# A change to a kernel

A Trainium2 kernel in raw Bass. Each change is traced through the code before it is run; then its result is given, and at the end why.

## The inputs

From the reference program:

~~~python
D_MODEL = 1024
BATCH = 1
SEQ = 256
DEPTH = 2
HEAD_DIM = 64
D_FF = 2816
MACARON_WEIGHT = 0.5
NORM_EPS = 1e-6
QBLK = 128
GATHER_QBLK = 16
NEG_INF = -1e30
FORCE_SCORE = 1e9
REL_BUCKETS = 32
REL_MAX_DIST = 1024
A_SLOT = 0
C_SLOT = 8
D_SLOT = 16
REL_SLOTS = 24
A_HEADS = 8
A_KV_HEADS = 2
A_WINDOW = 128
B_HEADS = 8
MLA_Q_RANK = 256
MLA_KV_RANK = 128
MLA_NOPE = 64
MLA_ROPE = 32
MLA_V = 64
ROPE_THETA = 10000.0
C_HEADS = 8
C_KV_HEADS = 2
CMP_BLOCK = 32
CMP_STRIDE = 16
CMP_HIDDEN = 256
SEL_BLOCK = 64
SEL_TOPK = 8
NSA_WINDOW = 256
D_HEADS = 8
MOBA_BLOCK = 256
MOBA_TOPK = 3
AB_COLS = (A_HEADS * HEAD_DIM, A_KV_HEADS * HEAD_DIM, A_KV_HEADS * HEAD_DIM, MLA_Q_RANK, MLA_KV_RANK, MLA_ROPE)
CD_COLS = (C_HEADS * HEAD_DIM,) + (C_KV_HEADS * HEAD_DIM,) * 6 + (3 * C_HEADS,) + (D_HEADS * HEAD_DIM,) * 3
AB_OUT = A_HEADS * HEAD_DIM + B_HEADS * MLA_V
CD_OUT = C_HEADS * HEAD_DIM + D_HEADS * HEAD_DIM
kernel_name = 'hybrid_swa_mla_nsa_moba_macaron'
def setup_inputs(seed: int = 0) -> dict:
    key = jax.random.key(seed)
    keys = iter(jax.random.split(key, 64))
    def normal(shape, scale):
        return scale * jax.random.normal(next(keys), shape, jnp.float32)
    def dense(fan_in, fan_out):
        return normal((fan_in, fan_out), fan_in ** -0.5)
    def gain(n):
        return 1.0 + normal((n,), 0.05)
    def add_ffn(d, prefix):
        d[prefix + '_pre'] = gain(D_MODEL)
        d[prefix + '_post'] = gain(D_MODEL)
        d[prefix + '_wg'] = dense(D_MODEL, D_FF)
        d[prefix + '_wu'] = dense(D_MODEL, D_FF)
        d[prefix + '_wd'] = dense(D_FF, D_MODEL)
    d = {}
    d['x'] = normal((BATCH, SEQ, D_MODEL), 1.0)
    d['rel_bias_table'] = normal((REL_BUCKETS, REL_SLOTS), 0.3)
    add_ffn(d, 'l0_ffn1')
    d['l0_mix_pre'] = gain(D_MODEL)
    d['l0_mix_post'] = gain(D_MODEL)
    d['l0_w_in'] = dense(D_MODEL, sum(AB_COLS))
    d['l0_sinks'] = normal((A_HEADS,), 0.5)
    d['l0_mla_q_norm'] = gain(MLA_Q_RANK)
    d['l0_mla_w_uq'] = dense(MLA_Q_RANK, B_HEADS * (MLA_NOPE + MLA_ROPE))
    d['l0_mla_kv_norm'] = gain(MLA_KV_RANK)
    d['l0_mla_w_ukv'] = dense(MLA_KV_RANK, B_HEADS * (MLA_NOPE + MLA_V))
    d['l0_w_out'] = dense(AB_OUT, D_MODEL)
    add_ffn(d, 'l0_ffn2')
    add_ffn(d, 'l1_ffn1')
    d['l1_mix_pre'] = gain(D_MODEL)
    d['l1_mix_post'] = gain(D_MODEL)
    d['l1_w_in'] = dense(D_MODEL, sum(CD_COLS))
    d['l1_nsa_pe_k'] = normal((CMP_BLOCK, HEAD_DIM), 0.3)
    d['l1_nsa_pe_v'] = normal((CMP_BLOCK, HEAD_DIM), 0.3)
    d['l1_nsa_wk1'] = dense(CMP_BLOCK * HEAD_DIM, CMP_HIDDEN)
    d['l1_nsa_wk2'] = dense(CMP_HIDDEN, HEAD_DIM)
    d['l1_nsa_wv1'] = dense(CMP_BLOCK * HEAD_DIM, CMP_HIDDEN)
    d['l1_nsa_wv2'] = dense(CMP_HIDDEN, HEAD_DIM)
    d['l1_w_out'] = dense(CD_OUT, D_MODEL)
    add_ffn(d, 'l1_ffn2')
    return d
def setup_inputs(seed=0):
    import zlib
    import numpy as np
    out = dict(_drawn_inputs(seed))
    spreads = {}
    factors = {'l0_sinks': 7.022,
     'l0_ffn2_post': 3.419,
     'l1_ffn1_post': 3.712,
     'l1_nsa_pe_k': 5.097,
     'l1_ffn2_pre': 2.966,
     'l1_ffn2_post': 4.397,
     'l1_mix_post': 3.24}
    for name, (base, spread) in spreads.items():
        noise = np.random.default_rng([zlib.crc32(name.encode()), seed]).standard_normal(out[name].shape)
        drawn = base * np.exp(spread * noise) if base else spread * noise
        out[name] = jnp.asarray(drawn.astype(out[name].dtype))
    for name, factor in factors.items():
        out[name] = (out[name] * factor).astype(out[name].dtype)
    return out
~~~

## The kernel

This version passes the check below. Parts that the changes do not touch are left out, as marked.

~~~python
import math
from contextlib import ExitStack
import numpy as np
import concourse.bass as bass
from concourse import mybir
F32 = mybir.dt.float32
F32R = mybir.dt.float32r
ALU = mybir.AluOpType
ACT = mybir.ActivationFunctionType
AX = mybir.AxisListType.X
P = 128
PART = P // 2
SEQ = 256
TILES = SEQ // P
D = 1024
# ... lines 16 to 20 left out
HEADS = 8
# ... lines 22 to 24 left out
CMP_BLOCK, CMP_STRIDE, CMP_HID = 32, 16, 256
NCMP = (SEQ - CMP_BLOCK) // CMP_STRIDE + 1
CPAD = 16
# ... lines 28 to 37 left out
FC = FB // P
PEEL = 3
MAIN = KD * 512
DOWN = FC * D
# ... lines 42 to 53 left out
def trunk(nc, a, out):
# ... lines 55 to 86 left out
    for name, k in job_counts:
        job_base[name] = n
        n += k
    XT_GROUPS = ((0,), (1, 2), (3, 4), (5, 6, 7))
    TURNS = {name: i for i, name in enumerate(("norm1", "out0", "norm2", "norm3", "norm4", "out1", "norm5"))}
    proj_base = {"w_in0": 0, "w_in1": 2 * len(MIX0_BLOCKS)}
    rstd_base, n = {}, 0
    for name, k in [("pre0", 2), ("post0", 2), ("pre1", 2), ("lat", 4), ("post1", 2), ("pre2", 2), ("post2", 2),
                    ("pre3", 2), ("post3", 2), ("pre4", 2), ("post4", 2), ("pre5", 2), ("post5", 2)]:
        rstd_base[name] = n
        n += k
    n_rstd = n
    ss_of, n = {}, 0
    for name, r in rstd_base.items():
        for i in range(4 if name == "lat" else 2):
            ss_of[r + i] = n
            n += 2 if name.startswith("post") else 1
    n_ss = n
    OUT = {"w_in0": [4, 8, 10], "up": [12, 16], "w_in1": [20, 22, 28, 30, 32, 34]}
    ATT = {"swa": 0, "mla": 1, "slc": 2, "win": 3, "moba": 4}
    UNITS = TILES * HEADS
    LAST_BASE = 2 * UNITS
    LAST_STEPS = ([(("slc", 0, hh), ("win", 0, hh)) for hh in range(HEADS)] + [(("slc", 1, hh),) for hh in range(HEADS)] +
                  [((name, t, hh),) for hh in range(HEADS) for name, t in (("win", 1), ("moba", 0))] +
                  [(("moba", 1, hh),) for hh in range(HEADS)])
    ALL_STEPS = LAST_BASE + len(LAST_STEPS)
    OUT_AT = {("swa", 0): 1, ("swa", 1): 2, ("mla", 0): 3, ("mla", 1): 4, ("cmp", 0): 5, ("cmp", 1): 6, ("slc", 0): 7,
              ("win", 0): 8, ("slc", 1): 9, ("win", 1): 10, ("moba", 0): 11, ("moba", 1): 12}
    HEAD_BANK = {("swa", 0): 6, ("swa", 1): 7, ("mla", 0): 6, ("mla", 1): 7, ("cmp", 0): 6, ("cmp", 1): 7, ("slc", 0): 6,
                 ("win", 0): 7, ("slc", 1): 1, ("win", 1): 7, ("moba", 0): 6, ("moba", 1): 1}
    FREED_BY = {("mla", 0): ("swa", 0), ("mla", 1): ("swa", 1), ("slc", 0): ("cmp", 0), ("win", 0): ("cmp", 1),
                ("win", 1): ("win", 0), ("moba", 0): ("slc", 0), ("moba", 1): ("slc", 1)}
    LAG_T, LAG_V = 3, 5
    AHEAD = {"swa": 4, "slc": 5}
    with ExitStack() as ctx:
        def sb(name, shape, dt=F32):
            return ctx.enter_context(nc.sbuf_tensor(name, shape, dt))
        def sem(name):
            return ctx.enter_context(nc.semaphore(name))
        ps = ctx.enter_context(nc.psum_tensor("ps", [P, 8, 512], F32))
        with nc.sbuf_tensor("lead", [P, 2 * HEADS * SEQ + MAIN], F32) as lead:
            pass
        bias = sb("bias", [P, 2 * HEADS, SEQ])
        raw = sb("raw", [P, 2, MAIN])
        w_hi = sb("w_hi", [P, 2, MAIN], F32R)
        w_lo = sb("w_lo", [P, 2, MAIN], F32R)
        with nc.sbuf_tensor("mix_k", [P, 2 * DOWN], F32R) as mix_k:
            pass
        raw_down = sb("raw_down", [P, DOWN])
        down_hi = sb("down_hi", [P, DOWN], F32R)
        down_lo = sb("down_lo", [P, DOWN], F32R)
        x = sb("x", [P, TILES, D])
        with nc.sbuf_tensor("moba_k", [P, TILES, D], F32R) as moba_k:
            pass
        xn = sb("xn", [P, TILES, D])
        xt_hi = sb("xt_hi", [P, KD, SEQ], F32R)
        xt_lo = sb("xt_lo", [P, KD, SEQ], F32R)
        gpost = sb("gpost", [P, D])
        h = sb("h", [P, TILES, FB])
        ht_hi = sb("ht_hi", [P, FC, SEQ], F32R)
        ht_lo = sb("ht_lo", [P, FC, SEQ], F32R)
        with nc.sbuf_tensor("end_hi", [P, DOWN], F32R) as end_hi, nc.sbuf_tensor("end_lo", [P, DOWN], F32R) as end_lo, \
                nc.sbuf_tensor("end_ht", [P, 2, FC, SEQ], F32R) as end_ht:
            pass
        heads = sb("heads", [P, 2 * DOWN])
        logit = sb("logit", [P, 3, SEQ])
        probt = sb("probt", [P, 3, SEQ])
        ident = sb("ident", [P, P])
        causal = sb("causal", [P, SEQ])
        cmp_off = sb("cmp_off", [P, TILES, CPAD])
        cmp_ok = sb("cmp_ok", [P, TILES, CPAD])
        small = sb("small", [P, S_COLS])
        half = sb("half", [P, 1])
        spare = sb("spare", [P, 1])
        sumsq = sb("sumsq", [P, n_ss])
        meansq = sb("meansq", [P, n_rstd])
        rstd = sb("rstd", [P, n_rstd])
        low = sb("low", [P, len(ATT) * UNITS])
        total = sb("total", [P, len(ATT) * UNITS])
        share = sb("share", [P, len(ATT) * UNITS])
        cmp_low = sb("cmp_low", [P, TILES, HEADS])
        cmp_sum = sb("cmp_sum", [P, TILES, HEADS])
        neg_sinks = sb("neg_sinks", [P, HEADS])
        sink_exp = sb("sink_exp", [P, UNITS])
        gate = sb("gate", [P, TILES, 3 * HEADS])
        hid = sb("hid", [P, 2, 2 * NCMP])
        rows_dram = nc.dram_tensor("bias_rows", [SLOTS, ROW], F32, kind="Internal").ap()
        qk = heads[:, 0:10 * SEQ].rearrange("p (s c) -> p s c", s=10)
        val = heads[:, 10 * SEQ:14 * SEQ].rearrange("p (t c) -> p t c", t=TILES)
        val2 = heads[:, 14 * SEQ:16 * SEQ].rearrange("p (t a c) -> p t a c", t=TILES, a=2)
        raw_end = xn[:, :, :].rearrange("p t c -> p (t c)")
        end_ht_hi, end_ht_lo = end_ht[:, 0, :, :], end_ht[:, 1, :, :]
        gcol = small[:, 0:G_COLS]
        w2v = small[:, S_W2V:S_W2K].rearrange("p (k d) -> p k d", k=2)
        w2k = small[:, S_W2K:S_ROPE].rearrange("p (k a d) -> p k a d", k=2, a=2)
        rope_cs = small[:, S_ROPE:S_SINKS].rearrange("p (t c) -> p t c", t=TILES)
        sinks = small[:, S_SINKS:S_COLS]
        zeros = nc.const_aps.tensor(0.0, (P, P), F32)
        first = lead[:, 2 * HEADS * SEQ + MAIN - KD - KD * (SEQ + 512):]
        first_gain = first[:, 0:KD]
        first_chunks = first[:, KD:].rearrange("p (k c) -> p k c", k=KD)
        first_xt = first_chunks[:, :, 0:SEQ]
        stage = xn
        bias_rows = logit[0:SLOTS, :, :].rearrange("p t c -> p (t c)")[:, 0:ROW]
        attn = raw_down[:, :].rearrange("p (t c) -> p t c", t=TILES)
        latent = val2[:, :, :, :].rearrange("p t a c -> p t (a c)")[:, :, 0:MLA_KV + ROPE]
        stack_q = end_hi[:, :].rearrange("p (s c) -> p s c", s=HEADS)
        stack_k = end_lo[:, 0:4 * SEQ].rearrange("p (low g c) -> p low g c", low=2, g=2)
        mla_qt = bias[:, HEADS:2 * HEADS, :]
        mla_kt = qk
        lat_hi = down_hi[:, 0:3 * SEQ].rearrange("p (k t) -> p k t", k=3)
        lat_lo = down_lo[:, 0:3 * SEQ].rearrange("p (k t) -> p k t", k=3)
        hid_rows = gpost[:, 0:512].rearrange("p (a b j c) -> p a b j c", a=2, b=2, j=4)
# ... lines 200 to 203 left out
        def both_keys(low_part, g, width):
            sel, win = sel_keys[:, low_part, g, 0:width], win_keys[:, low_part, g, 0:width]
            return bass.AP(tensor=sel.tensor, offset=sel.offset,
                           ap=[list(sel.ap[0]), [win.offset - sel.offset, 2], list(sel.ap[1])])
        moba_q = down_lo[:, :].rearrange("p (s c) -> p s c", s=HEADS)
        def moba_slots(i, par):
            lows = (down_hi[:, 1024 + 512 * par:1536 + 512 * par].rearrange("p (k c) -> p k c", k=2) if i == 0 else
                    (ht_hi, ht_lo)[par][:, :, :])
            return (moba_q[:, 4 * par + 2 * i:4 * par + 2 * i + 2, :],
                    moba_k[:, par, 512 * i:512 * i + 512].rearrange("p (k c) -> p k c", k=2), lows)
        def moba_keys(hh):
            _, hi, lo = moba_slots(hh // 4, hh % 2)
            return hi[:, hh % 4 // 2, :], lo[:, hh % 4 // 2, :]
        kcmp = end_ht[:, 0, 0, 0:4 * CPAD].rearrange("p (g low c) -> p g low c", g=2, low=2)
        kcmp_zero = end_ht[:, 0, 0, 0:4 * CPAD].bitcast(F32)
        hid_cols = probt[:, 0:2, :].rearrange("p a b -> p (a b)").rearrange("p (a b j c) -> p a b j c", a=2, b=2, j=4)
        mla_q = xn[:, :, 0:HEADS * MLA_K].rearrange("p t (h c) -> p t h c", h=HEADS)
        zk = logit[:, :, :].rearrange("p a b -> p (a b)")[:, 0:480].rearrange("p (m g c) -> p m g c", m=16, g=2)
        zv = heads[:, 8 * SEQ:8 * SEQ + 480].rearrange("p (m g c) -> p m g c", m=16, g=2)
        vcmp = h[:, :, :].rearrange("p g (a d) -> p g a d", a=4)
        branches = [flat.rearrange("p (h d) -> p h d", h=HEADS)
                    for flat in (h[:, :, :].rearrange("p t c -> p (t c)"), heads[:, 8 * SEQ:10 * SEQ])]
        hid_weights = bias[:, :, :].rearrange("p s c -> p (s c)").rearrange("p (m c) -> p m c", c=CMP_HID)
        def bias_of_slot(slot, keys):
            first = bias[:, slot, keys - 1:keys]
            return bass.AP(tensor=first.tensor, offset=first.offset, ap=[list(first.ap[0]), [-1, keys]])
        def latent_unit(u):
            return ATT["mla"] * UNITS <= u < (ATT["mla"] + 1) * UNITS
        def parts_of(u):
            if u < LAST_BASE:
                return ((("swa", "mla")[u // UNITS], u % UNITS // HEADS, u % HEADS),)
            return LAST_STEPS[u - LAST_BASE]
        def width_of(u):
            return sum(P * (t + 1) for _, t, _ in parts_of(u))
        def cols_of(u):
            at = 0
            for name, t, hh in parts_of(u):
                yield name, t, hh, slice(at, at + P * (t + 1)), column(name, t, hh)
                at += P * (t + 1)
        def column(name, t, hh):
            return UNITS * ATT[name] + HEADS * t + hh
        def units_by(u):
            return sum(len(parts_of(v)) for v in range(u + 1))
        def last_step(name, t):
            return max(u for u in range(ALL_STEPS) if (name, t, HEADS - 1) in parts_of(u))
        def own_bank(u):
            if u < UNITS * ATT["mla"]:
                return u % 6
            if latent_unit(u):
                return (1, 3, 4, 5, 2, 0)[(u - UNITS * ATT["mla"]) % 6]
            return (4, 5, 2, 0, 3)[(u - LAST_BASE) % 5]
        def score_bank(u):
            return ps[:, own_bank(u), SEQ:2 * SEQ]
# ... lines 257 to 263 stand in the diff
        def copied(u):
            mine = copied_by_act(u)
            return (pt_by_act if mine else pt_copied), sum(copied_by_act(v) == mine for v in range(u + 1))
# ... lines 267 to 273 stand in the diff
        first_hi, first_lo = sem("first_hi"), sem("first_lo")
        gate_landed, gate_hi = sem("gate_landed"), sem("gate_hi")
        small_landed, rows_landed = sem("small_landed"), sem("rows_landed")
        main_landed = [sem("main_landed0"), sem("main_landed1")]
        late_landed = [sem("late_landed0"), sem("late_landed1")]
        down_landed, end_landed = sem("down_landed"), sem("end_landed")
        gpost_landed = sem("gpost_landed")
        rows_stored, first_bias_landed, bias_landed = sem("rows_stored"), sem("first_bias_landed"), sem("bias_landed")
        main_hi, main_lo = sem("main_hi"), sem("main_lo")
        d_hi, d_lo = sem("d_hi"), sem("d_lo")
        end_ready, end_h, end_l = sem("end_ready"), sem("end_h"), sem("end_l")
        const_step, table_loaded = sem("const_step"), sem("table_loaded")
        ss_ready, ms_ready, rstd_ready = sem("ss_ready"), sem("ms_ready"), sem("rstd_ready")
        y_ready = sem("y_ready")
        y_scaled, x_new = sem("y_scaled"), sem("x_new")
        xt_ready, xt_h, xt_done = sem("xt_ready"), sem("xt_h"), sem("xt_done")
        t_ready, t_hi, t_done = sem("t_ready"), sem("t_hi"), sem("t_done")
        gu_ready, silu_done, h_ready = sem("gu_ready"), sem("silu_done"), sem("h_ready")
        ht_ready, ht_h, ht_l = sem("ht_ready"), sem("ht_h"), sem("ht_l")
        down_used = sem("down_used")
        rows_step = sem("rows_step")
        proj_ready, proj_out = sem("proj_ready"), sem("proj_out")
        up_ready, up_q_out, kv_out = sem("up_ready"), sem("up_q_out"), sem("kv_out")
        mla_turned, mla_q_done, mla_q_by_act = sem("mla_turned"), sem("mla_q_done"), sem("mla_q_by_act")
        lat_scaled, rope_turned, rope_out, rope_spread = sem("lat_scaled"), sem("rope_turned"), sem("rope_out"), sem("rope_spread")
        rope_step = sem("rope_step")
        scores_ready, logits_ready, probs_ready = sem("scores_ready"), sem("logits_ready"), sem("probs_ready")
        pt_ready, pt_copied, pt_by_act = sem("pt_ready"), sem("pt_copied"), sem("pt_by_act")
        pv_ready, head_out, share_step = sem("pv_ready"), sem("head_out"), sem("share_step")
        branch_added = sem("branch_added")
        sink_added, sink_done = sem("sink_added"), sem("sink_done")
        hid_landed = sem("hid_landed")
        hid_ready, hid_done, hid_turned = sem("hid_ready"), sem("hid_done"), sem("hid_turned")
        hid_summed, hid_low = sem("hid_summed"), sem("hid_low")
        hid_spread, hid_zero = sem("hid_spread"), sem("hid_zero")
        cmp_kv_ready, cmp_kv_done, vcmp_zero = sem("cmp_kv_ready"), sem("cmp_kv_done"), sem("vcmp_zero")
        cmp_s_ready, cmp_step, cmp_e, cmp_p_ready = sem("cmp_s_ready"), sem("cmp_step"), sem("cmp_e"), sem("cmp_p_ready")
        stack_hi, keys_doubled = sem("stack_hi"), sem("keys_doubled")
        mix_hi, mix_doubled, kcmp_hi = sem("mix_hi"), sem("mix_doubled"), sem("kcmp_hi")
        moba_hi, moba_doubled, moba_zeroed = sem("moba_hi"), sem("moba_doubled"), sem("moba_zeroed")
        neg_sinks_ready = sem("neg_sinks_ready")
        cmp_t_ready, cmp_t_done, cmp_o_ready = sem("cmp_t_ready"), sem("cmp_t_done"), sem("cmp_o_ready")
        gate_exp, gate_done = sem("gate_exp"), sem("gate_done")
        stored = sem("stored")
        block = ctx.enter_context(nc.Block())
        scale_a = -HEAD ** -0.5
        N_CONST = 9
        ROPE_K, ROPE_Q = 6, 18
        def main_view(buf, n, k, width):
            return buf[:, n % 2, k * 512:k * 512 + width]
        def wait_block_used(eng, n, g=lambda c, k: c):
            if n < 0:
                return
# ... lines 327 to 427 left out
        def _(sp):
# ... lines 429 to 443 left out
            def load_constants():
                sp.dma_start(bias_rows, a["bias_rows"]).then_inc(rows_landed, 16)
                sp.dma_start(small[:, :], a["small"]).then_inc(small_landed, 16)
                sp.dma_start(gpost[:, :], bass.AP(tensor=a[f"{STAGES[0]}_post"].tensor, offset=0, ap=[[0, P], [1, D]]))\
# ... lines 448 to 543 left out
        def _(pool):
# ... lines 545 to 550 left out
            step(pool.affine_select(out=ident[:, :], in_=ident[:, :], compare_op=ALU.not_equal, fill=1.0,
                                    base=0, pattern=[[-1, P]], channel_multiplier=1))
# ... lines 553 to 556 left out
            step(pool.affine_select(out=causal[:, P:SEQ], in_=causal[:, P:SEQ], compare_op=ALU.is_ge, fill=BIG,
                                    base=0, pattern=[[-1, P]], channel_multiplier=1))
            for m, fill in ((cmp_off, BIG), (cmp_ok, 0.0)):
                step(pool.affine_select(out=m[:, :, :], in_=m[:, :, :], compare_op=ALU.is_ge, fill=fill,
                                        base=1 - CMP_BLOCK, pattern=[[P, TILES], [-CMP_STRIDE, CPAD]],
# ... lines 562 to 623 left out
            for r in range(n_rstd):
# ... lines 625 to 645 left out
                if r == rstd_base["post4"]:
                    pool.wait_ge(rstd_ready, r)
                    pool.wait_ge(x_new, 4 * 4)
                    pool.memset(gpost[:, 0:512], 0.0).then_inc(hid_zero, 1)
# ... lines 650 to 672 left out
                if r == last_r:
                    pass
# ... lines 675 to 685 left out
        def _(act):
# ... lines 687 to 696 left out
            def load_gpost(s):
                act.dma_start(gpost[:, :], bass.AP(tensor=a[f"{s}_post"].tensor, offset=0, ap=[[0, P], [1, D]]))\
# ... lines 699 to 720 left out
            def turned_hi(name, t, gain=None, groups=range(len(XT_GROUPS))):
                base = TURNS[name]
                for i in groups:
                    group = XT_GROUPS[i]
                    act.wait_ge(xt_ready, 8 * base + 4 * t + i + 1)
# ... lines 726 to 807 left out
                    if isinstance(jc, int) and jc == FBLOCKS - 1:
                        act.wait_ge(end_landed, 16 * (u + 1))
                        act.activation(down_part(end_hi, part), down_part(raw_end, part), ACT.Copy).then_inc(d_hi, 1)
                        return
                    if part == 0:
                        act.wait_ge(down_landed, g(16 * (u * (FBLOCKS - 1) + jc + 1), 16))
                    act.activation(down_part(down_hi, part), down_part(raw_down, part), ACT.Copy).then_inc(d_hi, 1)
                def behind(jc, g):
                    turned_h(jc, g)
                    for part in range(2):
                        down_rows(jc, part, g)
                def step(jc, g, which=(0, 1)):
                    if jc >= 1:
                        behind(jc - 1, g)
                    silu(jc, 0, g)
                    if both_first(u, jc):
                        silu(jc, 1, g)
                    split_main(n0 + jc + 1, g, which)
                    if not both_first(u, jc):
                        silu(jc, 1, g)
                def fixed(c, k):
                    return c
                def first_step():
                    silu(0, 0, fixed)
                    silu(0, 1, fixed)
                    split_first(1, 4)
                    split_first(1, 5)
                if u == 0:
                    first_step()
                else:
                    step(0, fixed, which=(1,))
                step(1, fixed)
                with act.Fori(0, (FBLOCKS - PEEL) // 2) as i:
                    for q in range(2):
                        step(2 + q, lambda c, k, i=i: c + (2 * k if k != 32 else 32) * i)
                behind(FBLOCKS - 2, fixed)
                silu(FBLOCKS - 1, 0, fixed)
                for part in range(2):
                    down_rows(FBLOCKS - 1, part, fixed)
                turned_end(0)
                if n0 + FBLOCKS < total_blocks:
                    split_main(n0 + FBLOCKS)
                silu(FBLOCKS - 1, 1, fixed)
                join(s_no, lambda: turned_end(1))
            def project_out(j0, s_no, copies, tiles=range(TILES)):
                for t in tiles:
                    r = rstd_base[f"pre{s_no}"] + t
                    act.wait_ge(rstd_ready, r + 1)
                    act.wait_ge(proj_ready, j0 + t + 1)
                    for dst, src in copies(t):
                        act.activation(dst, src, ACT.Copy, scale=rstd[:, r:r + 1]).then_inc(proj_out, 1)
            def copy(u):
# ... lines 860 to 866 stand in the diff
                    act.wait_ge(logits_ready, units_by(u - 1) + i + 1)
                    act.activation(prob_slot(u)[:, keys], prob_slot(u)[:, keys], ACT.Exp,
                                   bias=low[:, at:at + 1], scale=-1.0, accum_out=total[:, at:at + 1]).then_inc(probs_ready, 1)
            def exps_ahead(name, ns=None):
                for n in ns or range(AHEAD[name]):
                    exp(UNITS * ATT[name] + n)
            def exps(name, count=UNITS, aside={}, copies=0):
                base = UNITS * ATT[name]
                ahead = AHEAD.get(name, 0)
                for u in range(base + copies, base + ahead - 2):
                    if copied_by_act(u):
                        copy(u)
                for u in range(base + ahead, base + count):
                    n = u % UNITS
                    t = n // HEADS
                    exp(u)
                    if u - base in aside:
                        aside[u - base]()
                    if u - base >= 2 and copied_by_act(u - 2):
                        copy(u - 2)
                    if u < UNITS and n % HEADS == HEADS - 1:
                        act.wait_ge(sink_added, t + 1)
                        cols = slice(HEADS * t, HEADS * (t + 1))
                        act.activation(sink_exp[:, cols], sink_exp[:, cols], ACT.Exp).then_inc(sink_done, 1)
            first_norm()
            ffn(0, 0)
            n0 = first_block["l0_mix"]
            j0 = proj_base["w_in0"]
            split_main(n0 + 1, which=(1,))
            project_out(j0, 1, lambda t: [(stage[:, t, 0:256], ps[:, 4 + t, 0:256]),
                                          (latent[:, t, :], ps[:, 4 + t, 256:416])])
            act.wait_ge(proj_out, OUT["w_in0"][0])
            lat, lat_r = ss_of[rstd_base["lat"]], rstd_base["lat"]
            for r, (src, width) in enumerate([(stage[:, 0, 0:256], MLA_Q), (stage[:, 1, 0:256], MLA_Q),
                                              (latent[:, 0, 0:MLA_KV], MLA_KV), (latent[:, 1, 0:MLA_KV], MLA_KV)]):
                act.activation(h[:, r % 2, 0:width], src, ACT.Square, accum_out=sumsq[:, lat + r:lat + r + 1])\
                   .then_inc(ss_ready, 1)
                if r == 1:
                    act.wait_ge(ss_ready, lat + 2)
            split_main(n0 + 2)
            project_out(j0 + 2, 1, lambda t: [(stage[:, t, 640:768], ps[:, 2 + t, 0:P]),
                                              (stage[:, t, 768:1024], ps[:, 2 + t, P:3 * P])])
            split_main(n0 + 3)
            for t in range(TILES):
                act.wait_ge(rstd_ready, lat_r + 3 + t)
                kv_latent = latent[:, t, 0:MLA_KV]
                act.activation(kv_latent, kv_latent, ACT.Copy, scale=rstd[:, lat_r + 2 + t:lat_r + 3 + t]).then_inc(lat_scaled, 1)
            act.wait_ge(t_ready, job_base["ka"] + 1)
            for g in range(2):
                rows = slice(64 * g, 64 * g + 64)
                act.activation(stack_k[rows, 0, g, :], t_bank(job_base["ka"])[rows, :], ACT.Copy).then_inc(stack_hi, 1)
            for k in range(3):
# ... lines 919 to 927 left out
            queries = lambda t: [(stage[:, t, 256:640], ps[:, t, 0:384])]
# ... lines 929 to 954 left out
            exps("mla", aside={8: lambda: latent_values(1)})
            turned_hi("out0", 0)
            act.wait_ge(pv_ready, 2 * UNITS)
# ... lines 958 to 968 left out
            project_out(j0, 4, lambda t: [(stage[:, t, 512:896], ps[:, 4 + t, 0:384]),
                                          (val2[:, t, 0, :], ps[:, 4 + t, 384:512])])
            project_out(j0 + 2, 4, lambda t: [(stage[:, t, 0:512], ps[:, 2 + t, :])], tiles=(0,))
# ... lines 972 to 978 left out
            project_out(j0 + 2, 4, lambda t: [(stage[:, t, 0:512], ps[:, 2 + t, :])], tiles=(1,))
# ... lines 980 to 982 left out
            window_and_gates = lambda t: [(stage[:, t, 896:1024], ps[:, 4 + t, 0:P]),
# ... lines 984 to 998 left out
            project_out(j0 + 6, 4, lambda t: [(stage[:, t, 0:512], ps[:, 2 + t, :])], tiles=(0,))
            split_late(n0 + 4)
            project_out(j0 + 6, 4, lambda t: [(stage[:, t, 0:512], ps[:, 2 + t, :])], tiles=(1,))
# ... lines 1002 to 1005 left out
            project_out(j0 + 8, 4, lambda t: [(stage[:, t, 512:1024], ps[:, 4 + t, :])], tiles=(0,))
# ... lines 1007 to 1020 left out
            project_out(j0 + 8, 4, lambda t: [(stage[:, t, 512:1024], ps[:, 4 + t, :])], tiles=(1,))
# ... lines 1022 to 1027 left out
            copy(LAST_BASE)
            project_out(j0 + 10, 4, lambda t: [(val[:, t, :], ps[:, 2 - t, :])], tiles=(1,))
            exps("slc", ALL_STEPS - LAST_BASE, copies=1)
            turned_hi("out1", 0)
            act.wait_ge(pv_ready, ALL_STEPS)
# ... lines 1033 to 1037 left out
        def _(pe):
# ... lines 1039 to 1058 left out
            def turn_half(name, at, i):
                turn_two(job_base[name] + i, lambda t, k: stage[:, t, at + (2 * i + k) * P:at + (2 * i + k + 1) * P])
# ... lines 1061 to 1214 left out
            def attention(parts, base, count, turned=None, aside={}):
                def scores(u):
                    names = [name for name, _, _ in parts_of(u)]
                    name, t, hh = parts_of(u)[0]
                    if latent_unit(u) and (u - base) % 2 == 0 and u - base < HEADS:
                        pe.wait_ge(*((mla_q_done, 1), (mla_q_done, 2), (mla_q_by_act, 1), (mla_q_done, 3))[(u - base) // 2])
                        if u == base:
                            pe.wait_ge(kv_out, 2)
                            pe.wait_ge(rope_spread, 1)
                    if u == UNITS * ATT["mla"] + 3:
                        pe.wait_ge(proj_out, OUT["up"][0] + 2)
                    if u == UNITS * ATT["mla"] + 4:
                        pe.wait_ge(proj_out, OUT["up"][0] + 3)
                    _, q_of, k_of, _ = parts[name]
                    depth = 6 if u < LAST_BASE else 5
                    if u - base >= depth:
# ... lines 1231 to 1237 left out
                    if u == LAST_BASE + 2:
                        pe.wait_ge(proj_out, OUT["w_in1"][5] - 1)
                    if u == LAST_BASE + 3:
                        pe.wait_ge(cmp_t_done, 1)
                    if u == LAST_BASE + 4:
                        pe.wait_ge(t_done, job_base["qd"] + 1)
                    if u == LAST_BASE:
# ... lines 1245 to 1264 left out
                def values(u):
                    pe.wait_ge(*copied(u))
                    for name, t, hh, cols, _ in cols_of(u):
                        if hh == 0 and (name, t) in FREED_BY:
                            pe.wait_ge(head_out, OUT_AT[FREED_BY[name, t]])
                        if (name, t, hh) == ("mla", 0, 0):
                            pe.wait_ge(mla_q_done, 3)
                        if (name, t, hh) == ("mla", 1, 0):
# ... lines 1273 to 1283 left out
                    ins.then_inc(pv_ready, 1)
                ahead = AHEAD.get(parts_of(base)[0][0], 0)
                def first_scores(ns=range(ahead)):
                    for n in ns:
                        scores(base + n)
                def first_turns():
                    for n in range(LAG_T, ahead):
                        turn_probs(base + n - LAG_T)
                def run():
                    if by_pairs(base):
# ... lines 1294 to 1298 left out
                def pair(n):
                    turned_ahead = max(ahead - LAG_T, 0)
                    for v in (n - 1, n):
                        if ahead <= v < count:
                            scores(base + v)
                    for v in (n - 4, n - 3):
                        if turned_ahead <= v < count:
                            turn_probs(base + v)
                    if turned and n == count + LAG_V:
                        turn_first_rows()
                    for v in (n - 7, n - 6):
                        if 0 <= v < count:
                            values(base + v)
# ... lines 1312 to 1314 left out
                def turn_first_rows():
                    pe.wait_ge(logits_ready, units_by(base + count - 1))
                    for v in range(base + count - (6 if base < LAST_BASE else 5), base + count - 3):
                        pe.wait_ge(*copied(v))
                    pe.wait_ge(head_out, OUT_AT[parts_of(base + count - 1)[0][0], 0])
# ... lines 1320 to 1322 left out
                def step(n):
                    if n < count:
                        scores(base + n)
                    if n in aside:
                        aside[n]()
                    if LAG_T <= n < count + LAG_T:
                        turn_probs(base + n - LAG_T)
                    if turned and n == count + LAG_T - 1:
                        turn_first_rows()
                    if n >= LAG_V and (n - LAG_V) % 2 == 1:
                        values(base + n - LAG_V - 1)
                        values(base + n - LAG_V)
# ... lines 1335 to 1354 left out
            def turn_k_and_latents():
                def latents(t, k):
                    if k < 2:
                        return stage[:, t, k * P:(k + 1) * P]
# ... lines 1359 to 1361 left out
                turn_pairs("ka", lambda t, k: stage[:, t, 768:768 + P], 1)
                turn_pairs("lat", latents, 3)
            def turn_queries(t):
                pe.wait_ge(proj_out, OUT["w_in0"][2] - 1 + t)
                job = job_base["qa"] + t
                turn(job, [(t_bank_four(job)[:, k, :], stage[:, t, 256 + k * P:256 + (k + 1) * P]) for k in range(4)])
            project(n0 + 2, 4, 384, 0, between=turn_k_and_latents, beside={4: lambda: turn_queries(0)})
            first_swa, turn_first_swa, run_swa = attention({"swa": ("swa", lambda hh: stack_q[:, hh, :], lambda hh: (stack_k[:, 0, hh // 4, :], stack_k[:, 1, hh // 4, :]),
                                                    lambda kt, hh: stage[:, kt, 896 + HEAD * (hh // 4):896 + HEAD * (hh // 4) + HEAD])},
                                           0, UNITS, aside={UNITS + 1: lambda: turn_rope_keys()})
# ... lines 1372 to 1397 left out
            for u in range(UNITS - 3, UNITS):
                pe.wait_ge(*copied(u))
            pe.wait_ge(logits_ready, UNITS)
# ... lines 1401 to 1433 left out
            _, _, run_mla = attention({"mla": ("mla", lambda hh: mla_qt[0:MLA_K, hh, :], lambda hh: (mla_kt[0:MLA_K, hh, :],),
                                            lambda kt, hh: val[:, kt, hh * HEAD:(hh + 1) * HEAD])}, UNITS, UNITS,
                                   turned="out0", aside=mla_aside)
            run_mla()
            w_out("out0", n0 + 4, 1, OUT_AT["mla", 1])
# ... lines 1439 to 1443 left out
            def turn_compressed_inputs():
                pe.wait_ge(proj_out, OUT["w_in1"][0])
                turn_pairs("kvk", lambda t, k: stage[:, t, 512:512 + P], 1)
                turn_pairs("ks", lambda t, k: stage[:, t, 768:768 + P], 1)
                turn_pairs("kvv", lambda t, k: stage[:, t, 512 + P:512 + 2 * P], 1)
# ... lines 1449 to 1468 left out
            def turn_window_keys_and_hidden():
                pe.wait_ge(proj_out, OUT["w_in1"][2])
                turn_pairs("kw", lambda t, k: stage[:, t, 896:1024], 1)
# ... lines 1472 to 1510 left out
            def compressed_values(t):
                pe.wait_ge(t_done, job_base["kd"] + t + 1)
                pe.wait_ge(cmp_t_done, 1)
                for g in range(2):
                    ins = mm(ps[:, 6 + t, g * 256:(g + 1) * 256], probt[:, t, g * P:(g + 1) * P],
                             vcmp[:, g, :, :].rearrange("p a d -> p (a d)"), True, True)
                ins.then_inc(cmp_o_ready, 1)
            first_last, turn_first_probs, run_last = attention({
# ... lines 1519 to 1524 left out
                LAST_BASE, ALL_STEPS - LAST_BASE, turned="out1")
# ... lines 1526 to 1534 left out
        def _(dve):
# ... lines 1536 to 1569 left out
            def y_scale(s_no, t, parts=range(2)):
# ... lines 1571 to 1574 left out
                for part in parts:
                    cols = slice(part * 512, part * 512 + 512)
                    dve.wait_ge(ss_ready, ss_of[r + t] + part + 1)
                    dve.scalar_tensor_tensor(xn[:, t, cols], ps[:, 2 * t + part, :], weight, gpost[:, cols],
# ... lines 1579 to 1648 left out
                def step(jc, g, which=(0, 1)):
                    if jc >= 1:
                        behind(jc - 1, g)
                    mul(jc, 0, g)
                    if both_first(u, jc):
                        mul(jc, 1, g)
                    split_main(n0 + jc + 1, g(2 * (n0 + jc + 1) + 1, 2), which)
                    if not both_first(u, jc):
                        mul(jc, 1, g)
                    turn_h(jc, g)
                def fixed(c, k):
                    return c
                def first_step():
                    mul(0, 0, fixed)
                    mul(0, 1, fixed)
                    split_first(1, 4)
                    split_first(1, 5)
                if u == 0:
                    first_step()
                else:
                    step(0, fixed, which=(1,))
                step(1, fixed)
                with dve.Fori(0, (FBLOCKS - PEEL) // 2) as i:
                    for q in range(2):
                        step(2 + q, lambda c, k, i=i: c + 2 * k * i)
                behind(FBLOCKS - 2, fixed)
                mul(FBLOCKS - 1, 0, fixed)
                for part in range(2):
                    down_rows(FBLOCKS - 1, part, fixed)
                turned_end(0)
                if n0 + FBLOCKS < total_blocks:
                    split_main(n0 + FBLOCKS)
                mul(FBLOCKS - 1, 1, fixed)
                join(s_no, lambda: turned_end(1))
            def link(ins):
                shares[0] += 1
                ins.then_inc(share_step, 1)
                dve.wait_ge(share_step, shares[0])
            def attention(parts, base, count, sums, outputs, turned=None, aside={}):
                def logits(u):
                    dve.wait_ge(scores_ready, u + 1)
                    if u >= 6:
                        dve.wait_ge(pt_ready, u - 5)
                    for name, _, hh, keys, at in cols_of(u):
                        first = neg_sinks[:, hh:hh + 1] if name == "swa" else 3.0e38
                        dve.tensor_tensor_reduce(prob_slot(u)[:, keys], score_bank(u)[:, keys],
                                                 parts[name](hh, keys.stop - keys.start), 1.0, first, ALU.add, ALU.min,
                                                 low[:, at:at + 1]).then_inc(logits_ready, 1)
                    if u < UNITS and u % HEADS == HEADS - 1:
                        dve.wait_ge(logits_ready, u + 1)
                        cols = slice(u + 1 - HEADS, u + 1)
                        dve.tensor_tensor(sink_exp[:, cols], low[:, cols], sinks[:, :], ALU.add).then_inc(sink_added, 1)
                def copy(u):
# ... lines 1702 to 1708 stand in the diff
                    for n in ns:
                        logits(base + n)
                def first_copies():
                    for n in range(LAG_T, ahead):
                        if not copied_by_act(base + n - LAG_T):
                            copy(base + n - LAG_T)
                def run():
                    for n in range(ahead, count + LAG_V + 1):
                        step(n)
                def turned_copy(n):
# ... lines 1719 to 1729 stand in the diff
                        turned_lo(turned, 0)
                    if n - LAG_V in outputs:
                        outputs[n - LAG_V]()
                return first_logits, first_copies, run
            def head_bank(name, t):
                return ps[:, HEAD_BANK[name, t], :].rearrange("p (h d) -> p h d", h=HEADS)
            def columns(name, t):
                return slice(column(name, t, 0), column(name, t, HEADS))
            def shares_of(name, t, extra=False, gate_no=None):
                cols = columns(name, t)
                dve.wait_ge(probs_ready, units_by(last_step(name, t)))
                source = total[:, cols]
                if extra:
                    dve.wait_ge(sink_done, t + 1)
                    link(dve.tensor_tensor(share[:, cols], source, sink_exp[:, HEADS * t:HEADS * (t + 1)], ALU.add))
                    source = share[:, cols]
                link(dve.reciprocal(share[:, cols], source))
                if gate_no is not None:
                    link(dve.tensor_tensor(share[:, cols], share[:, cols],
                                           gate[:, t, HEADS * gate_no:HEADS * (gate_no + 1)], ALU.mult))
            def shares_of_both(t):
                dve.wait_ge(probs_ready, units_by(last_step("win", t)))
                both = slice(column("slc", 0, 0), column("moba", 0, 0))
                shares_at, totals_at = (buf[:, both].rearrange("p (b t h) -> p t b h", b=2, t=TILES)[:, t, :, :]
                                        for buf in (share, total))
                link(dve.reciprocal(shares_at, totals_at))
                link(dve.tensor_tensor(shares_at, shares_at, gate[:, t, HEADS:3 * HEADS].rearrange("p (b h) -> p b h", b=2),
                                       ALU.mult))
            def shares_of_next():
                dve.wait_ge(probs_ready, units_by(last_step("moba", 0)))
                both, gated = slice(column("win", 1, 0), column("moba", 0, HEADS)), columns("win", 1)
                link(dve.reciprocal(share[:, both], total[:, both]))
                link(dve.tensor_tensor(share[:, gated], share[:, gated], gate[:, 1, 2 * HEADS:3 * HEADS], ALU.mult))
            def scale(name, t, col):
                dve.wait_ge(pv_ready, last_step(name, t) + 1)
                dst = attn[:, t, col:col + 512].rearrange("p (h d) -> p h d", h=HEADS)
                dve.tensor_tensor(dst, head_bank(name, t), spread(share[:, columns(name, t)], [P, HEADS, HEAD]),
                                  ALU.mult).then_inc(head_out, 1)
            def scale_branch(i, name, t):
                dve.wait_ge(pv_ready, last_step(name, t) + 1)
                if i >= 2:
                    dve.wait_ge(branch_added, i - 1)
                dve.tensor_tensor(branches[i % 2], head_bank(name, t), spread(share[:, columns(name, t)], [P, HEADS, HEAD]),
                                  ALU.mult).then_inc(head_out, 1)
            for i in range(len(FIRST_PIECES[0])):
                for k in range(first_start(0, i), first_start(0, i) + FIRST_PIECES[0][i]):
                    if k < BY_DVE:
                        dve.wait_ge(gate_landed if k == 0 else first_landed[0][k], 16)
                        dve.tensor_scalar(xt_hi[:, k, :], first_xt[:, k, :], first_gain[:, k:k + 1], None, ALU.mult)\
                           .then_inc(first_x_dve, 1)
                    x_is_high(dve, k)
                    dve.scalar_tensor_tensor(xt_lo[:, k, :], first_xt[:, k, :], first_gain[:, k:k + 1],
                                             xt_hi[:, k, :].bitcast(F32), ALU.mult, ALU.subtract).then_inc(first_x_lo, 1)
# ... lines 1783 to 1824 left out
            first_swa, _, run_swa = attention({"swa": lambda hh, keys: bias_of_slot(hh, keys)}, 0, UNITS,
                                           {8: lambda: shares_of("swa", 0, extra=True), 16: lambda: shares_of("swa", 1, extra=True)},
                                           {8: lambda: scale("swa", 0, 0), 16: lambda: scale("swa", 1, 0)},
                                           aside={UNITS + 3: lambda: rope_keys()})
# ... lines 1829 to 1844 left out
            _, _, run_mla = attention({"mla": lambda hh, keys: causal[:, SEQ - keys:SEQ]}, UNITS, UNITS,
                                   {8: lambda: shares_of("mla", 0), 16: lambda: shares_of("mla", 1)},
                                   {8: lambda: scale("mla", 0, 512), 16: lambda: scale("mla", 1, 512)},
# ... lines 1848 to 1967 left out
            dve.tensor_copy(probt[:, 0:2, :], ps[:, 0, :].rearrange("p (t c) -> p t c", t=TILES)).then_inc(cmp_t_done, 1)
# ... lines 1969 to 1974 left out
            first_last, copy_first_probs, run_last = attention(
                {"slc": lambda hh, keys: bias_of_slot(hh, keys), "win": lambda hh, keys: bias_of_slot(hh, keys),
                 "moba": lambda hh, keys: bias_of_slot(HEADS + hh, keys)}, LAST_BASE, ALL_STEPS - LAST_BASE,
# ... lines 1978 to 2041 left out
~~~

## The check

Each version is built for the chip and then run in the instruction-level simulator with its race detector on. The run must end, and the outputs must be finite and agree with the reference within bounds. A version can fail by a data race, a semaphore race, a deadlock, NaN or inf, wrong values, a read of memory that it has not written, or a refusal by the build. The simulator fills memory that was never written with NaN and refuses most reads of bytes that still belong to an earlier tile.

## Change 1, to the kernel above

~~~diff
--- before.py
+++ after.py
@@ -257,7 +257,7 @@
         def turned_bank(u):
             return ps[:, own_bank(u), 0:SEQ]
         def by_pairs(base):
-            return base != UNITS * ATT["mla"]
+            return base == LAST_BASE
         def copied_by_act(u):
             by_turns = LAST_BASE + 2 * HEADS <= u < LAST_BASE + 4 * HEADS
             return u // UNITS != ATT["mla"] and u % HEADS in ((0, 3, 6) if by_turns else (0, 2))
@@ -267,7 +267,12 @@
         def prob_slot(u):
             return logit[:, u % 6, :] if u % 6 < 3 else gpost[:, (u % 6 - 3) * SEQ:(u % 6 - 2) * SEQ]
         def probt_slot(u):
-            return probt[:, u % 4, :] if u % 4 < 3 else gpost[:, 3 * SEQ:4 * SEQ]
+            if u >= LAST_BASE and u % 6 >= 4:
+                return stage[:, 0, (u % 6 - 4) * SEQ:(u % 6 - 3) * SEQ]
+            slot = u % 6 if u >= LAST_BASE else u % 4
+            return probt[:, slot, :] if slot < 3 else gpost[:, 3 * SEQ:4 * SEQ]
+        def slot_read(u):
+            return u - 3 if u < LAST_BASE else max(u - 5, LAST_BASE)
         x_landed = [sem(f"x_landed{t}") for t in range(TILES)]
         first_x_hi, first_x_lo, first_x_dve = sem("first_x_hi"), sem("first_x_lo"), sem("first_x_dve")
         first_landed = [[sem(f"first_landed{n}_{i}") for i in range(len(m))] for n, m in enumerate(FIRST_PIECES)]
@@ -860,7 +865,7 @@
                 keys = width_of(u)
                 act.wait_ge(pt_ready, u + 1)
                 if u >= 4:
-                    act.wait_ge(pv_ready, u - 3)
+                    act.wait_ge(pv_ready, slot_read(u))
                 act.activation(probt_slot(u)[:, 0:keys], turned_bank(u)[:, 0:keys], ACT.Copy).then_inc(pt_by_act, 1)
             def exp(u):
                 for i, (_, _, _, keys, at) in enumerate(cols_of(u)):
@@ -1702,7 +1707,7 @@
                     keys = width_of(u)
                     dve.wait_ge(pt_ready, u + 1)
                     if u >= 4:
-                        dve.wait_ge(pv_ready, u - 3)
+                        dve.wait_ge(pv_ready, slot_read(u))
                     dve.tensor_copy(probt_slot(u)[:, 0:keys], turned_bank(u)[:, 0:keys]).then_inc(pt_copied, 1)
                 ahead = AHEAD.get(parts_of(base)[0][0], 0)
                 def first_logits(ns=range(ahead)):
@@ -1719,11 +1724,15 @@
                     if LAG_T <= n < count + LAG_T and not copied_by_act(base + n - LAG_T):
                         copy(base + n - LAG_T)
                 def step(n):
+                    copy_first = by_pairs(base) and n % 2 == 1
+                    if copy_first:
+                        turned_copy(n)
                     if n < count:
                         logits(base + n)
                     if n in aside:
                         aside[n]()
-                    turned_copy(n)
+                    if not copy_first:
+                        turned_copy(n)
                     if n - LAG_T + 1 in sums:
                         sums[n - LAG_T + 1]()
                     if turned and n == count + LAG_T:
~~~

### Trace

1. The hunks, in order.
 - `by_pairs` becomes `base == LAST_BASE`. With UNITS = 16 and LAST_BASE = 32, the swa pass (base 0) moves from `pair` to `step` on PE, mla stays on `step`, and the last pass stays on `pair`.
 - `probt_slot` for u >= 32 goes from four slots to six: `probt` 0..2, `gpost[768:1024]`, `stage[:, 0, 0:256]` and `stage[:, 0, 256:512]`. `slot_read` is new.
 - ACT `copy` waits `pv_ready` at `slot_read(u)`.
 - DVE `copy` does the same.
 - DVE `step` runs `turned_copy(n)` before `logits(n)` for odd n in the last pass only.

2. The wait value. `values(u)` ends with one `ins.then_inc(pv_ready, 1)`, so `pv_ready >= k` means units 0..k-1 are read.
 - Six slots: u reuses the slot of u-6, so the need is u-5. `max(u - 5, LAST_BASE)` gives 32 for u = 32..37, then 33 at 38, 34 at 39, and 66 at u = 71.
 - At u = 38 slot 2 was last used by u = 32, and `pv_ready >= 33` covers unit 32.
 - At the change from mod 4 to mod 6, units 28..31 lie in `probt` 0..2 and the `gpost` tail. The floor of 32 covers all of them.
 - For u < 32 the value is u-3, as before. The count closes.

3. Does the slot overlap `prob_slot`? Input slots are `logit` 0..2 and `gpost[0:768]`; output uses `gpost[768:1024]`, `probt` and `stage`. There is no overlap. The widest step is 256 columns (slc and win of tile 0 are 128 + 128; tile 1 is 256), which fits each slot. `stage = xn` is F32 SBUF on 128 partitions, legal as an output of an ACT or DVE copy and as a PE operand. The operands are legal.

4. Slots reached earlier than before: u = 32 now takes `probt[:, 2]` and u = 33 the `gpost` tail (formerly units 34 and 35). The compressed branch uses `probt[:, 0:2, :]`: the DVE copy incrementing `cmp_t_done`, then `compressed_values`. Slot 2 is not in that range, and slot 0 is now first written at u = 36, later than the old u = 32. `hid_rows` and the Pool memset printed use only `gpost[:, 0:512]`. The new order gives more room to the compressed reads.

5. Who else owns `stage[:, 0, 0:512]` when u = 34 and u = 35 are copied?
 - `project_out(j0 + 6, ...)` writes `stage[:, t, 0:512]`, the moba queries. `project_out(j0 + 8, ...)` writes 512:1024, outside the slots. `val` and `val2` live in `heads`, so PE values of the last pass do not come from `stage`.
 - The readers of 0:512 are the "qd" turns on PE. `scores` waits `t_done` at `job_base["qd"] + 1` for u = 36, so the first qd job precedes it. That covers one job; is a second qd job possibly later than the write?
 - The copy of u = 34 is by ACT (34 % 8 = 2), after `pt_ready >= 35`; u = 35 is by DVE, after `pt_ready >= 36`. With AHEAD 5, `first_turns` covers only n = 3, 4, units 32 and 33. Turn 34 is therefore in `run_last`.
 - The printed end of the last `attention` call passes `turned="out1"` and no aside, so qd turns have no printed place inside `run_last`; its moba scores consume them, which puts them before it. The call sites at lines 1526 to 1534 are left out.
 - The Trainium skill's TensorE page states that MATMULs start and complete in program order, and a PE transpose is a MATMUL with its mode on. An increment on turn 34 thus follows every earlier qd read.
 - ACT's write of qd precedes, since PE's turn consumed it. The suspicion closes on `act.wait_ge(pt_ready, u + 1)`.

6. Does something refill `xn` before the last values read? `y_scale` writes `xn` from the product of `w_out`, which PE issues after `run_last`; ACT also holds `act.wait_ge(pv_ready, ALL_STEPS)` before the rest. `raw_end` is `xn` too, but its loads serve the ffn blocks; the SP lines that issue them are left out. The results of `y_scale` must themselves pass through that buffer after this point, so no early load follows from printed lines.

7. DVE order in the last pass, relative numbers.
 - n = 5 (odd): copy(2) belongs to ACT, so logits(5) runs alone. n = 6: logits(6), copy(3). n = 7: copy(4) first, then logits(7).
 - PE with odd pairs: pair 7 issues scores 6, 7, turns 3, 4, values 0, 1. Scores 7 need the bank of unit 2, copied already. Turn 4 needs exp 4, done ahead. DVE copy(4) then waits only on pair 7, and logits(7) follows.
 - With even pairs: pair 8 issues scores 7, 8, turns 4, 5. Scores 8 need copied(3), DVE step 6. Turn 4 is free of logits(7), turn 5 needs logits(5). No cycle.
 - Middle, n = 21 odd: copy(18) needs turn 18, in pair 21 or 22. That pair's scores need copies up to 16 or 17, copy(16) by ACT (48 % 8 = 0) and copy(17) from step 20; its turns need logits up to 18 or 19. The logits and copy(17) are earlier on DVE; ACT's copy(16) comes after exp(18), whose logits(18) are earlier too. The slot wait needs values(12), in pair 19 or 18.
 - Last, n = 41: copy(38) follows turn 38, and there are no logits; n = 42 has copy(39); at 43 `LAG_T <= n < count + LAG_T` is false.
 - `logits(u)` waits `pt_ready` u-5, the turn of u-6, from an earlier pair. The order closes without deadlock, and each copy semaphore still rises in order of u.

8. ACT in the last pass: `copy(LAST_BASE)` is unit 32. The first loop of `exps` covers 33 and 34, taking 34. Then exp(u) is followed by copy(u-2). Relative copy(n-4) waits on turns whose probabilities come from exps issued earlier on ACT. The loosened `pv_ready` wait adds no dependence.

9. The swa pass on `step`: base 0, AHEAD 4, depth 6.
 - n = 4: scores 4, turn 1. n = 6: scores 6 (bank 0, after copied(0)), turn 3, values 0, 1. n = 20: values 14, 15, the last.
 - copy(u) waits `pv_ready` u-3, values of u-4: issued at PE step u+2 for even u or u+1 for odd u, before turn u at step u+3. Step u+2 needs copied(u-3) and copied(u-4), both earlier on DVE and ACT.
 - DVE order is logits(n) then copy(n-3), unchanged there. ACT exp(n) before copy(n-2) needs only logits(n), and turn n-2 at PE step n+1 needs copied(n-5). No cycle.
 - At n = 17 `aside[n]()` runs `turn_rope_keys`, before turn 14; DVE's `rope_keys` is at 19. The body and `run`'s `else` branch (lines 1294 to 1298) are left out, as is the pair form's aside. The `step` form prints its own aside call, so the call is not lost. Its bank waits cannot be checked.

10. PSUM banks: `own_bank` and `HEAD_BANK` are untouched. Scores reuse a bank after the copy of the unit six or five back, and values of the heads listed in `FREED_BY` wait on `head_out`. The reordered DVE copy reads the bank of n-3, which PE does not rewrite before that copy counts. The PSUM page of the Trainium skill warns about two engines in one bank and quadrant; here the turn increment precedes the read and the copy count precedes the next write.

11. Weighing: no fault stands in the printed lines. The riskiest new access is the copy into `stage[:, 0, 0:512]` over the moba queries, closed by `pt_ready` on a later PE turn; next is the swa aside at step 17, with its bank waits unseen. The forecast is that the version passes.

Verdict before the run: it passes the check (chance of passing: 80 in 100).

### Result

The version failed with a data race.

~~~text
RaceCondition: Single-core race (core 0)
WRITE(xn) without proper synchronization with prior op READ(moba_k) which is Pool instruction #107, but this WRITE is only synchronized with Pool instructions through #100.
Prior Instruction I-626 :  PL TensorCopy wait:S[moba_hi]>=5 out=[dt.float32r@moba_k_set+131072:[[2048, 64], [1, 512]]] in=[dt.float32r@moba_k_set:[[2048, 64], [1, 512]]]  update:S[moba_doubled]++1
Current Instruction I-1583 : ACT Activation wait:S[pv_ready]>=32 out=[dt.float32@xn_set:[[2048, 128], [1, 256]]] in=[dt.float32@ps_set+1024:[[4096, 128], [1, 256]], 0, 1, 0] func=ActivationFunctionType.Copy  update:S[pt_by_act]++1
~~~

## Trying a fix

The write is ACT's copy of u = 34: `ps_set+1024` is bank 2, `own_bank(34)`, and `pv_ready` >= 32 is `slot_read(34)`. Slot 34 % 6 = 4 is `stage[:, 0, 0:256]`. The unordered read is Pool's #107, which copies `moba_k` partitions 0..63 into 64..127; the write covers Pool only through #100. `moba_k` is opened and released just before `xn`, so both share bytes. `moba_slots(0, 0)` keeps high moba keys in `moba_k[:, 0, 0:512]`, exactly both new slots, and moba scores read them almost to the pass's end. Step 5 followed only the `stage` name. Waiting for Pool would still destroy keys. A repair needs bytes outside `xn`. A separate 256-column tensor gives five slots; reuse then needs unit u - 5 read, hence `pv_ready` u - 4.

~~~diff
--- before.py
+++ after.py
@@ -171,4 +171,5 @@
         gate = sb("gate", [P, TILES, 3 * HEADS])
         hid = sb("hid", [P, 2, 2 * NCMP])
+        probt_more = sb("probt_more", [P, SEQ])
         rows_dram = nc.dram_tensor("bias_rows", [SLOTS, ROW], F32, kind="Internal").ap()
         qk = heads[:, 0:10 * SEQ].rearrange("p (s c) -> p s c", s=10)
@@ -268,10 +269,10 @@
             return logit[:, u % 6, :] if u % 6 < 3 else gpost[:, (u % 6 - 3) * SEQ:(u % 6 - 2) * SEQ]
         def probt_slot(u):
-            if u >= LAST_BASE and u % 6 >= 4:
-                return stage[:, 0, (u % 6 - 4) * SEQ:(u % 6 - 3) * SEQ]
-            slot = u % 6 if u >= LAST_BASE else u % 4
+            if u >= LAST_BASE and u % 5 == 4:
+                return probt_more[:, :]
+            slot = u % 5 if u >= LAST_BASE else u % 4
             return probt[:, slot, :] if slot < 3 else gpost[:, 3 * SEQ:4 * SEQ]
         def slot_read(u):
-            return u - 3 if u < LAST_BASE else max(u - 5, LAST_BASE)
+            return u - 3 if u < LAST_BASE else max(u - 4, LAST_BASE)
         x_landed = [sem(f"x_landed{t}") for t in range(TILES)]
         first_x_hi, first_x_lo, first_x_dve = sem("first_x_hi"), sem("first_x_lo"), sem("first_x_dve")
~~~

Units 32 and 33 keep slots 2 and 3, unit 34 takes `probt_more`, and 35 and 36 take slots 0 and 1. Unit 37 waits for 33, covering unit 32; unit 71 waits for 67, covering unit 66. No copied probability touches the moba keys. The main risk is space: the new tensor adds 1 KiB per partition, and sizes such as `S_COLS` are not printed. A later fault hidden by the first is also possible, but the order looks sound. Chance of passing: 76 in 100.

The patched version passed the check.

The run confirms that the fault is gone and that the extra 1 KiB per partition fits; the patched version was not run on a chip. The patch cures the fault: `probt_more` has bytes of its own, so the moba keys stay whole, and from u = 37 on the wait is exactly what five slots need. It gives up the sixth slot, and from u = 37 on a copy waits for one more unit of values than the change intended.

## Why change 1 failed

A slot is free only if no tensor over the same bytes holds live data. The printed allocation gives `xn` the bytes of `moba_k`, and by `moba_keys` columns 0:256 are head 0 and 256:512 head 2. The first moba unit, `("moba", 0, 0)`, is u = 49, and head 2 of tile 1 reads its keys at u = 66. The lines that hand the keys to the moba scores are left out (within 1519 to 1524); that they take them from `moba_keys` is inferred from that helper, while the race report itself shows Pool reading these bytes. Before the change, copies went only to `probt` and the `gpost` tail, so no copy of the pass overwrote these keys. A chip would be harmed: keys replaced by probabilities, or a torn Pool copy (not run).

The trace in hindsight. Step 5 asked the right question, "Who else owns `stage[:, 0, 0:512]`", but followed only the names `stage`, `val` and `val2`. It then declared "The readers of 0:512 are the "qd" turns on PE", assuming that one name owns those bytes. The printed `with` of `moba_k`, its `pass`, and the line of `xn` after it show the second owner. `moba_slots` and `LAST_STEPS` show what it holds and until when.

Step 3's "There is no overlap" is true against `prob_slot` only. Step 6 looked for a refill of `xn` by later stages, not for live data already there under another name. Step 11 then closed the riskiest access on `pt_ready`, which orders PE turns and says nothing of Pool's copy or of keys to be read later. Step 8 also calls the `pv_ready` wait loosened, which is true only from u = 36 on: for u = 32 to 34 the floor of 32 asks for more than u - 3 did, and u = 35 is unchanged. This did not cause the failure. The slot counts in step 2 and the queue orders in step 7 hold, and the patched version applies the same count to five slots.

To carry over. When a change puts new data in an existing buffer, list every tensor allocated over the same bytes, including one opened and closed with `pass` just before it, and check when each holds live data.
